# A change to a kernel

A Trainium2 kernel in raw Bass. Each change is traced through the code before it is run; then its result is given, and at the end why.

## The inputs

From the reference program:

~~~python
D_MODEL = 1024
BATCH = 1
SEQ = 256
DEPTH = 2
HEAD_DIM = 64
A_HEADS = 4
IDX_HEADS = 8
IDX_DIM = 64
DSA_TOPK_MAX = 256
DSA_IDX_SCALE = (IDX_HEADS ** -0.5) * (IDX_DIM ** -0.5)
B_HEADS = 4
MOBA_BLOCK = 256
MOBA_TOPK = 3
MOBA_Q_CHUNK = 64
C_HEADS = 8
Q_BLOCK = 128
D_FF = 2816
ROPE_THETA = 10000.0
RMS_EPS = 1e-6
A_WIDTH = A_HEADS * HEAD_DIM
B_WIDTH = B_HEADS * HEAD_DIM
C_WIDTH = C_HEADS * HEAD_DIM
MIX_WIDTH = A_WIDTH + B_WIDTH + C_WIDTH
IN_SIZES = (A_WIDTH, HEAD_DIM, HEAD_DIM, IDX_HEADS * IDX_DIM, IDX_DIM, IDX_HEADS,
            B_WIDTH, B_WIDTH, B_WIDTH,
            C_WIDTH, C_WIDTH, C_WIDTH, C_HEADS, C_WIDTH)
IN_WIDTH = sum(IN_SIZES)
POOL_WIDTH = 512
POOL_WINDOWS = (2, 4, 8, 16)
POOL_GROUPS = len(POOL_WINDOWS)
POOL_GROUP_DIM = POOL_WIDTH // POOL_GROUPS
GLA_HEADS = 4
GLA_DK = 64
GLA_DV = 128
GLA_KEY_WIDTH = GLA_HEADS * GLA_DK
GLA_VAL_WIDTH = GLA_HEADS * GLA_DV
GLA_GATE_RANK = 16
GLA_GATE_TAU = 16.0
GLA_CHUNK = 64
MLA_HEADS = 8
def setup_inputs(seed=0):
    out = dict(first_inputs(seed))
    for name, value in second_inputs(seed + 1).items():
        if name != "x":
            out[name + "_2"] = value
    return out
def setup_inputs(seed=0):
    import zlib
    import numpy as np
    out = dict(_drawn_inputs(seed))
    spreads = {}
    factors = {'a_q_norm': 3.562,
     'a_k_norm': 3.149,
     'b_q_norm': 3.802,
     'b_k_norm': 4.117,
     'c_q_norm': 3.568,
     'c_k_norm': 3.326,
     'norm_post_mix_2': 2.733,
     'norm_post_ffn_2': 3.663,
     'pool_scale_2': 3.296,
     'gla_norm_2': 5.078,
     'mla_q_norm_2': 8.0,
     'mla_kv_norm_2': 8.0}
    for name, (base, spread) in spreads.items():
        noise = np.random.default_rng([zlib.crc32(name.encode()), seed]).standard_normal(out[name].shape)
        drawn = base * np.exp(spread * noise) if base else spread * noise
        out[name] = __import__('jax').numpy.asarray(drawn.astype(out[name].dtype))
    for name, factor in factors.items():
        out[name] = (out[name] * factor).astype(out[name].dtype)
    return out
~~~

## The kernel

This version passes the check below. Parts that the changes do not touch are left out, as marked.

~~~python
from contextlib import ExitStack
import math
import numpy as np
import concourse.bass as bass
from concourse import mybir
F32 = mybir.dt.float32
F32R = mybir.dt.float32r
BF16 = mybir.dt.bfloat16
I32 = mybir.dt.int32
U32 = mybir.dt.uint32
ALU = mybir.AluOpType
ACT = mybir.ActivationFunctionType
AX_X = mybir.AxisListType.X
# ... lines 14 to 25 left out
MIX1 = (("I_Q", 384, 512), ("A_Q", 0, 256), ("A_K", 256, 64), ("A_V", 320, 64), ("I_K", 896, 64),
# ... lines 27 to 29 left out
I_Q, A_Q, A_K, A_V, I_K, I_W, C_F, C_Q, C_K, C_V, B_Q, B_K, C_G, B_V = (
# ... lines 31 to 155 left out
def build(nc, w, out):
    with ExitStack() as ctx:
# ... lines 158 to 186 left out
        ps = ctx.enter_context(nc.psum_tensor("ps", [P, 8, 512], F32))
# ... lines 188 to 217 left out
        S = {n: sem(n) for n in (
            "post_mean", "post_root", "turn_done", "thi_ready", "tlo_ready", "rows_ready", "gmean", "groot",
            "proj_ready", "normed", "rope_ready", "cqk_ready", "qkT_done", "qkT_ready",
            "idx_done", "relu_ready", "idx_used", "mask_ready", "absz_ready", "ln_ready", "logf_ready",
            "cum_done", "aug_ready", "scores_done", "max_ready", "exp_ready", "pT_done", "pT_ready", "o_done",
# ... lines 223 to 241 left out
        def piece_lo(dve, i, q):
# ... lines 243 to 245 left out
            nc.vector.tensor_tensor(w_lo[:, i, a:a + n], raw[:, i, a:a + n], w_hi[:, i, a:a + n].bitcast(F32),
                                    ALU.subtract).then_inc(low_ready if last else first_lo, 1)
# ... lines 248 to 254 left out
        def split_lo(dve, i):
            if i >= NP_:
                return
            dve.wait_ge(high_ready, i + 1)
            s, n = i % RING, n_of(i)
            nc.vector.tensor_tensor(w_lo[:, s, 0:n], raw[:, s, 0:n], w_hi[:, s, 0:n].bitcast(F32),
                                    ALU.subtract).then_inc(low_ready, 1)
# ... lines 262 to 302 left out
        proj = region(0, (TT, IN1))
# ... lines 304 to 306 left out
        log_f = region(10656, (TT, P))
# ... lines 308 to 310 left out
        forget_rest = proj[:, 0, I_Q:I_Q + SEQ]
# ... lines 312 to 332 left out
        z_f, z_abs, z_ln = (stat[:, 80 + 16 * i:96 + 16 * i].rearrange("p (t n) -> p t n", t=TT) for i in range(3))
# ... lines 334 to 345 left out
        def score_all(n):
            return ps[:, 0:2, :].rearrange("p b (c n) -> p b c n", c=2)[:, :, :, 0:n]
        def row_block(bl, t):
# ... lines 349 to 355 left out
            return proj[:, t, c0:c0 + P]
        def batches1():
            out_ = []
            def head(qb, kb, hd, qt, nk, shared):
                r = slice(64 * (hd % 2), 64 * (hd % 2) + 64)
                return (qkT[r, qb + hd // 2, qt * P:(qt + 1) * P], qkT[r, kb + (0 if shared else hd // 2), 0:nk])
            for name, qb, kb, vc, h0, gate, shared in (("c", 12, 16, C_V, 0, True, False), ("c", 12, 16, C_V, 4, True, False),
                                                       ("a", 0, 2, A_V, 0, False, True), ("b", 8, 10, B_V, 0, False, False)):
                for qt in range(TT):
                    nk = (qt + 1) * P
                    mix0 = {"a": 0, "b": 256, "c": 512}[name] + 64 * h0
                    out_.append(dict(
                        kind=name, qt=qt, nk=nk, scale=1.0, p=p1, pT=pT1,
                        main=[head(qb, kb, h0 + i, qt, nk, shared) for i in range(4)],
                        aug=[(head_rows[:, h0 + i:h0 + i + 1].to_broadcast([P, P]), forget[:, 0:nk]) for i in range(4)] if gate else None,
                        v=[[proj[:, kt, vc + (0 if shared else 64 * (h0 + i)):vc + (0 if shared else 64 * (h0 + i)) + 64]
# ... lines 372 to 374 left out
        def batches2():
            out_ = []
            for h0 in (0, 4):
                for qt in range(TT):
                    nk = (qt + 1) * P
                    out_.append(dict(
                        kind="m", qt=qt, nk=nk, scale=96 ** -0.5, p=p2, pT=pT2,
                        main=[(mla_qT[0:96, h0 + i, qt * P:(qt + 1) * P], mla_kT[0:96, h0 + i, 0:nk]) for i in range(4)],
# ... lines 383 to 425 left out
        def _(pe):
# ... lines 427 to 641 left out
            def batch_scores(b):
                for k in range(4):
                    q, key = b["main"][k]
                    nc.tensor.matmul(score_bank(k, b["nk"]), q, key, start=k < 2, stop=False, skip_group_check=True)
                if b["aug"] is not None:
                    for k in range(4):
                        q, key = b["aug"][k]
                        nc.tensor.matmul(score_bank(k, b["nk"]), q, key, start=False, stop=False, skip_group_check=True)
                for k in range(4):
                    d = score_bank(k, b["nk"])
                    if b["kind"] == "a":
                        m = nc.tensor.matmul(d, neg_ident[:, :], unsel[:, b["qt"], 0:b["nk"]],
                                             start=False, stop=True, skip_group_check=True)
                    else:
                        m = nc.tensor.matmul(d[:, b["nk"] - P:b["nk"]], neg_ident[:, :], later_bf[:, :], start=False,
# ... lines 657 to 677 left out
            def mixer1(s, i0):
# ... lines 679 to 690 left out
                def index_scores(*units):
                    qt = IDX_UNITS[units[0]][0]
                    nk = (qt + 1) * P
# ... lines 694 to 696 left out
                    for x in range(2):
                        for u in units:
                            hd = IDX_UNITS[u][1][x]
                            r = slice(64 * (hd % 2), 64 * (hd % 2) + 64)
                            mm = nc.tensor.matmul(ps[:, IDX_BANK[u], x * SEQ:x * SEQ + nk], qkT[r, 3 + hd // 2, qt * P:(qt + 1) * P],
                                                  qkT[r, 7, 0:nk], start=x == 0, stop=True, skip_group_check=True)
# ... lines 703 to 725 left out
                def after_part(m):
# ... lines 727 to 729 left out
                    if m == 5:
                        pe.wait_ge(S["qkT_ready"], 3)
                        index_scores(0, 1)
                        pe.wait_ge(S["logf_ready"], 1)
                        upto_all = const[:, CONST_AT["upto"][0]:CONST_AT["upto"][0] + SEQ]
                        nc.tensor.matmul(ps[:, 1, 0:SEQ], log_f[:, 0, :], upto_all, start=True, stop=False, skip_group_check=True)
                        nc.tensor.matmul(ps[:, 1, P:SEQ], log_f[:, 1, :], cst("upto"), start=False, stop=True,
# ... lines 737 to 787 left out
            def mixer2(s, l, i0):
# ... lines 789 to 804 left out
                def gla_sums():
                    pe.wait_ge(S["logf_ready"], 1)
# ... lines 807 to 997 left out
        def _(act):
            due = Due()
            def next_x(s, c, wait=True):
                if wait:
                    act.wait_ge(h_ready, due("h_ready"))
                nc.scalar.activation(x_hi(c), h[:, c, :], ACT.Copy, scale=gains[:, s, c:c + 1]).then_inc(xhi_ready, 1)
            def square(src, c):
                nc.scalar.activation(squares[:, c, :], src, ACT.Square).then_inc(sq_ready, 1)
            def post_gain(s, c, src):
                nc.scalar.activation(gained[:, c, :], src, ACT.Copy, scale=gains[:, POST_GAIN[s], c:c + 1]).then_inc(gained_ready, 1)
            def turned_hi(mdue, n, gain, dst, o=0, bank=0, singly=False):
                for c in range(n):
                    if c % 2 == 0:
                        act.wait_ge(S["turn_done"], mdue("turn_done"))
                    m = nc.scalar.activation(dst[:, o + c, 0, :], ps[:, bank + (c if singly else c // 2), (c % 2) * SEQ:(c % 2 + 1) * SEQ], ACT.Copy,
                                             scale=gain[:, c:c + 1])
# ... lines 1014 to 1024 left out
            def ffn(s, i0, post_norm):
                due("root_ready")
                for p in range(2 * STEPS):
# ... lines 1028 to 1034 left out
                        act.wait_ge(scaled_ready, due("scaled_ready"))
                        nc.scalar.activation(g_tmp, g_tmp, ACT.Silu).then_inc(silu_ready, 1)
                    else:
                        act.wait_ge(hid_ready, due("hid_ready"))
                        nc.scalar.copy(hid_hl[:, p - 1:p + 1, 0, :], u_tmp.rearrange("p (f n) -> p f n", f=2)).then_inc(hidhi_ready, 1)
                    if s == 0 and p == 2:
                        act.dma_start(pos_i[:, :], w["pos"]).then_inc(pos_in, 16)
                        act.dma_start(const[:, SETUP_W:], w["const"][:, SETUP_W:]).then_inc(tables_in, 16)
                        act.dma_start(small1[:, :, :], w["small1"]).then_inc(small1_in, 16)
                        act.dma_start(small2[:, :], w["small2"][0]).then_inc(small2_in, 16)
                    if s == 0 and p == 6:
                        act.wait_ge(const_in, 16)
                        nc.scalar.activation(neg_ident[:, :], ident, ACT.Copy, scale=NEG).then_inc(setup_done, 1)
                        nc.scalar.copy(later_bf[:, :], cst("later")).then_inc(setup_done, 1)
                        act.wait_ge(tables_in, 16)
                        nc.scalar.copy(head_rows[:, :], cst("head_rows")).then_inc(setup_done, 1)
                    if s == LAST and p in (7, 10, 13, 16):
                        n = (p - 7) // 3
                        act.wait_ge(hrows_done, n + 1)
                        nc.scalar.copy(h_rows[:, n // 2, 512 * (n % 2):512 * (n % 2) + 512], ps[:, 7, :]).then_inc(hrows_ready, 1)
                    if s == 0 and p == 2 * STEPS - 2:
                        act.wait_ge(ang_set, 1)
                        for x in range(2):
                            nc.scalar.activation(rope2[:, x], rope2_ang[:, x], ACT.Sin).then_inc(sin_set, 1)
                if s == LAST:
                    for x in range(2 * len(DOWN_ROWS) - 3):
                        split_hi(act, i0 + 2 * STEPS + x + 3)
                        if x == len(DOWN_ROWS) - 1:
                            for t in range(TT):
                                row_square(0, t)
                    for t in range(TT):
                        act.wait_ge(token_done, t + 1)
                        row_square(1, t)
                    return
                for q in range(KC // 2):
                    split_hi(act, i0 + 2 * STEPS + 3 * q + 3)
                    split_hi(act, i0 + 2 * STEPS + 3 * q + 4)
                    for c in (2 * q, 2 * q + 1):
                        if post_norm and q == KC // 2 - 1:
                            wait_chunk(act, s, c)
                            square(ps[:, down_bank(c), 0:SEQ], c)
                        elif post_norm:
                            act.wait_ge(h_ready, due("h_ready"))
                            square(gained[:, c, :], c)
                        else:
                            next_x(s + 1, c)
                            if c < KC - 2:
                                square(h[:, c, :], c)
                    if q < KC // 2 - 1:
                        split_hi(act, i0 + 2 * STEPS + 3 * q + 5)
                        if post_norm:
                            for c in (2 * q, 2 * q + 1):
                                post_gain(s, c, gained[:, c, :])
                if post_norm:
                    for c in (KC - 2, KC - 1):
                        post_gain(s, c, ps[:, down_bank(c), 0:SEQ])
                    due("root_ready")
                    split_hi(act, i0 + 2 * STEPS + 14)
                    after_post(s)
                else:
                    for c in (KC - 2, KC - 1):
                        square(h[:, c, :], c)
# ... lines 1097 to 1107 stand in the diff
                act.wait_ge(S["pT_done"], pT_before[i] + 2)
                nc.scalar.copy(batches[i]["pT"][:, 1, :], ps[:, 3, :]).then_inc(S["pT2_ready"], 1)
            def evacuate(i0, m):
                (g, last), (c0, n, _, _) = groups_of(WIN1)[m], WIN1[m]
                if not last:
                    return
                act.wait_ge(part_used, i0 + m + 1)
                if g == 0:
                    act.wait_ge(root_ready, due("root_ready"))
                for t in range(TT):
                    e = nc.scalar.activation(proj[:, t, c0:c0 + n], ps[:, 4 + 2 * (g % 2) + t, 0:n], ACT.Copy, scale=rstd[:, t:t + 1])
                e.then_inc(S["proj_ready"], 1)
            def mixer1(s, l, i0):
                mdue = Due()
                act.wait_ge(tables_in, 16)
                act.wait_ge(gains_scaled, 1)
                act.wait_ge(sets_clear, MIXERS_BEFORE[s])
                c_gain = small1[:, l, 392:394]
                def group_squares(c0, n, buf):
                    sq = buf[:, 0:2 * n].rearrange("p (t n) -> p t n", t=TT)
                    for t in range(TT):
                        nc.scalar.activation(sq[:, t, :], proj[:, t, c0:c0 + n], ACT.Square).then_inc(S["gsq_ready"], 1)
                def qk_copy(u):
                    blks, _, bank = QK_UNITS[u]
                    n = len(blks) * SEQ
                    act.wait_ge(S["qkT_done"], u + 1)
                    dst = qkT[:, blks[0]:blks[0] + len(blks), :].rearrange("p a b -> p (a b)")
                    if blks[0] >= 12:
                        x = blks[0] // 16
                        e = nc.scalar.activation(dst, ps[:, bank, 0:n], ACT.Copy, scale=c_gain[:, x:x + 1])
                    else:
                        e = nc.scalar.copy(dst, ps[:, bank, 0:n])
                    e.then_inc(S["qkT_ready"], 1)
                def relu(u):
                    qt, _ = IDX_UNITS[u]
                    act.wait_ge(S["idx_done"], u + 1)
                    if u >= 2:
                        act.wait_ge(S["idx_used"], u - 1)
                    nk = (qt + 1) * P
                    nc.scalar.activation(relu_r[:, u % 2, :, 0:nk], ps[:, IDX_BANK[u], :].rearrange("p (a n) -> p a n", a=2)[:, :, 0:nk],
                                         ACT.Relu).then_inc(S["relu_ready"], 1)
                def weights(i):
                    batch_weights(B1, i)
                def turned_p(i):
                    batch_turned(B1, i)
                def exponentials_next():
                    nc.scalar.activation(stat[:, 209:210], ones_col[:, 0:1], ACT.Exp)
                def forget_terms():
                    act.wait_ge(S["cum_done"], 1)
                    cum = ps[:, 1, 0:SEQ]
                    nc.scalar.copy(forget[:, :], cum).then_inc(S["aug_ready"], 1)
                def within_part(m):
                    if m == 4:
                        act.wait_ge(S["absz_ready"], 1)
                        nc.scalar.activation(z_ln, z_abs, ACT.Exp, scale=-1.0).then_inc(S["ln_ready"], 1)
                        act.wait_ge(S["ln_ready"], 1)
                        nc.scalar.activation(z_abs, z_ln, ACT.Ln, bias=1.0).then_inc(S["ln_ready"], 1)
                        exponentials_next()
                    if m == 5:
                        qk_copy(2)
                    if m == 7:
                        relu(4)
# ... lines 1170 to 1175 left out
                def after_part(m):
# ... lines 1177 to 1185 left out
                    if m in (3, 5, 7):
# ... lines 1187 to 1189 left out
                        group_squares(*{3: (A_Q, 320), 5: (C_Q, 512), 7: (C_K, 512)}[m], squares_early)
# ... lines 1191 to 1219 left out
                    if m == 13:
                        act.wait_ge(S["proj_ready"], 7)
                        for t in range(TT):
                            gate = proj[:, t, C_G:C_G + 512]
# ... lines 1224 to 1241 left out
            def mixer2(s, l, i0):
# ... lines 1243 to 1246 left out
                def evac(m, logits=ACT.Sigmoid):
# ... lines 1248 to 1251 left out
                    for a, b, func in ((0, G_R, ACT.Copy), (G_R, POOL_U, ACT.Silu), (POOL_U, GATES, ACT.Copy), (GATES, IN2, logits)):
# ... lines 1253 to 1255 left out
                        for t in range(TT):
                            dst = gates[:, t, a - GATES:b - GATES] if a >= GATES else proj2[:, t, a:b]
                            e = nc.scalar.activation(dst, ps[:, 4 + 2 * (g % 2) + t, a - c0:b - c0], func, scale=rstd[:, t:t + 1])
                    e.then_inc(S["proj_ready"], 1)
                def evac_queries(m):
# ... lines 1261 to 1263 left out
                    for t in range(TT):
                        e = nc.scalar.activation(qf[:, t, c0:c0 + n], ps[:, 4 + 2 * (g % 2) + t, 0:n], ACT.Copy, scale=group_rs[:, t:t + 1])
                    e.then_inc(S["proj_ready"], 1)
                def evac_keys(m):
# ... lines 1268 to 1271 left out
                    for t in range(TT):
                        heads_ = ps[:, 4 + 2 * (g % 2) + t, :].rearrange("p (c n) -> p c n", n=P)
                        nc.scalar.activation(k_full[:, t, :].rearrange("p (c n) -> p c n", n=96)[:, h0:h0 + 4, 0:64], heads_[:, :, 0:64],
                                             ACT.Copy, scale=group_rs[:, 2 + t:3 + t])
                        e = nc.scalar.activation(v2[:, t, :].rearrange("p (c n) -> p c n", n=64)[:, h0:h0 + 4, :], heads_[:, :, 64:128],
                                                 ACT.Copy, scale=group_rs[:, 2 + t:3 + t])
# ... lines 1278 to 1288 left out
                def within_part(m):
# ... lines 1290 to 1292 left out
                    if m == 9:
                        act.wait_ge(S["cums_done"], 1)
                        act.wait_ge(S["logf_ready"], 1)
                        nc.scalar.activation(e_up, ps[:, 0, :], ACT.Exp, scale=1 / 16).then_inc(S["exps_ready"], 1)
                        nc.scalar.activation(e_down, ps[:, 0, :], ACT.Exp, scale=-1 / 16).then_inc(S["exps_ready"], 1)
                        nc.scalar.activation(e_end, ps[:, 1, :], ACT.Exp, scale=1 / 16).then_inc(S["exps_ready"], 1)
                        nc.scalar.activation(decay.rearrange("p a b -> p (a b)"), ps[:, 2, 0:8], ACT.Exp, scale=1 / 16).then_inc(S["exps_ready"], 1)
# ... lines 1300 to 1312 left out
                def after_part(m):
# ... lines 1314 to 1342 left out
                    if m == 6:
                        act.wait_ge(S["absz_ready"], 1)
                        nc.scalar.activation(la_t[:, :, :], la_t[:, :, :], ACT.Exp, scale=-1.0).then_inc(S["ln_ready"], 1)
                        act.wait_ge(S["ln_ready"], 1)
                        nc.scalar.activation(la_t[:, :, :], la_t[:, :, :], ACT.Ln, bias=1.0).then_inc(S["ln_ready"], 1)
# ... lines 1348 to 1412 left out
        def _(dve):
            due = Due()
            chain = [0]
            def step(ins):
                chain[0] += 1
                ins.then_inc(dve_step, 1)
                dve.wait_ge(dve_step, chain[0])
# ... lines 1420 to 1422 left out
            def next_x_lo(s, c):
                dve.wait_ge(xhi_ready, due("xhi_ready"))
                nc.vector.scalar_tensor_tensor(x_lo(c), h[:, c, :], gains[:, s, c:c + 1], x_hi(c).bitcast(F32), ALU.mult,
                                               ALU.subtract).then_inc(xlo_ready, 1)
            def add_square(c, last=KC - 1):
# ... lines 1428 to 1433 left out
                else:
                    step(m)
            def token_roots(bank):
                dve.wait_ge(sum_done, due("sum_done"))
                step(nc.vector.tensor_scalar(eps_ms, ps[:, bank, 0:TT], EPS / D, EPS * EPS, ALU.mult, ALU.add))
                nc.vector.tensor_scalar(rstd, ps[:, bank, 0:TT], 1 / D, EPS, ALU.mult, ALU.add).then_inc(mean_ready, 1)
            def row_factor(bank):
                dve.wait_ge(bcast_done, due("bcast_done"))
                step(nc.vector.tensor_copy(row_b, ps[:, bank, SEQ:2 * SEQ]))
            def post_norm(s, bank, scaled, part, after, added=0):
                for c in range(added, KC - 1):
                    if c == 3:
                        split_lo(dve, part)
# ... lines 1447 to 1479 left out
                split_lo(dve, after)
                for c in range(KC):
                    dve.wait_ge(sq_ready, due("sq_ready"))
                for n in (4, 2):
                    step(nc.vector.tensor_tensor(squares[:, 0:n, :], squares[:, 0:n, :], squares[:, n:2 * n, :], ALU.add))
                nc.vector.tensor_tensor(acc, squares[:, 0, :], squares[:, 1, :], ALU.add).then_inc(acc_ready, 1)
            def turned_lo(mdue, n, gain, dst, o=0, bank=0, singly=False):
                for c in range(n):
                    if singly or c % 2 == 0:
                        dve.wait_ge(S["thi_ready"], mdue("thi_ready"))
                    m = nc.vector.scalar_tensor_tensor(dst[:, o + c, 1, :], ps[:, bank + (c if singly else c // 2), (c % 2) * SEQ:(c % 2 + 1) * SEQ],
                                                       gain[:, c:c + 1], dst[:, o + c, 0, :].bitcast(F32), ALU.mult, ALU.subtract)
                    if singly or c % 2 == 1 or c == n - 1:
                        m.then_inc(S["tlo_ready"], 1)
            def last_rows(i0):
# ... lines 1495 to 1497 left out
                for x in range(2 * len(DOWN_ROWS) - 3):
                    split_lo(dve, i0 + 2 * STEPS + x + 3)
                    if x == len(DOWN_ROWS) - 1:
                        dve.wait_ge(last_gain_in, 16)
                        for t in range(TT):
                            dve.wait_ge(outsq_ready, t + 1)
                            gain_rows(0, t)
                            step(nc.vector.scalar_tensor_tensor(eps_ms[:, t:t + 1], group_ss[:, t:t + 1], 1 / D, eps_ms[:, t:t + 1], ALU.mult, ALU.add))
                for t in range(TT):
# ... lines 1507 to 1509 left out
                    step(gain_rows(1, t))
# ... lines 1511 to 1515 left out
            def ffn(s, i0, post_norm_):
                def both(dst, p):
# ... lines 1518 to 1524 left out
                    return nc.vector.tensor_reduce(dst.rearrange("p (f n) -> p f n", f=2), ps[:, b:b + 2, :].rearrange("p b (x n) -> p b n x", x=2),
                                                   AX_X, ALU.add).then_inc(up_free, 1)
# ... lines 1527 to 1534 left out
                def hidden_lo(j):
                    dve.wait_ge(hidhi_ready, due("hidhi_ready"))
                    nc.vector.tensor_tensor(hid_hl[:, 2 * j:2 * j + 2, 1, :], u_tmp.rearrange("p (f n) -> p f n", f=2),
                                            hid_hl[:, 2 * j:2 * j + 2, 0, :].bitcast(F32), ALU.subtract).then_inc(hidlo_ready, 1)
                both(g_tmp, 0)
                if s == 0:
                    for c in range(5, KC):
                        add_square(c)
                    split_lo(dve, i0 + 3)
                    both(u_tmp, 1)
                    split_lo(dve, i0 + 4)
                if CHUNKWISE[s]:
                    both(u_tmp, 1)
                    split_lo(dve, i0 + 3)
                token_roots(STATS_FFN)
                due("root_ready")
                if CHUNKWISE[s]:
                    split_lo(dve, i0 + 4)
                elif s:
                    split_lo(dve, i0 + 3)
# ... lines 1555 to 1557 left out
                if s and not CHUNKWISE[s]:
                    split_lo(dve, i0 + 4)
                hidden(0)
                for j in range(1, STEPS):
                    both(g_tmp, 2 * j)
                    hidden_lo(j - 1)
                    scaled_gate(j)
                    split_lo(dve, i0 + 2 * j + 3)
                    both(u_tmp, 2 * j + 1)
                    hidden(j)
                    split_lo(dve, i0 + 2 * j + 4)
                    if s == 0 and j == 4:
                        angles()
                    if s == 0 and j in (5, 6):
                        in_half_turns(j - 5)
                    if s == 0 and j in (7, 8):
                        narrowed(j - 7)
                    if s == 0 and j == 9:
                        query_gains()
                hidden_lo(STEPS - 1)
                if s == LAST:
                    last_rows(i0)
                    return
                for q in range(KC // 2):
                    if post_norm_ and q == KC // 2 - 1:
                        add_square(KC - 4, KC - 2)
                        add_square(KC - 3, KC - 2)
                        split_lo(dve, i0 + 2 * STEPS + 3 * q + 3)
                        split_lo(dve, i0 + 2 * STEPS + 3 * q + 4)
                        break
                    split_lo(dve, i0 + 2 * STEPS + 3 * q + 3)
                    if q < KC // 2 - 1:
                        split_lo(dve, i0 + 2 * STEPS + 3 * q + 4)
                    for c in (2 * q, 2 * q + 1):
                        b = down_bank(c)
                        t = gained[:, c, :]
                        wait_chunk(dve, s, c)
                        m = nc.vector.tensor_reduce(t, ps[:, b, :].rearrange("p (x n) -> p n x", x=2), AX_X, ALU.add)
                        if post_norm_:
                            m.then_inc(h_ready, 1)
                            if c >= 2:
                                add_square(c - 2)
                            continue
                        step(m)
                        step(nc.vector.scalar_tensor_tensor(t, t, 0.5, row_b, ALU.mult, ALU.mult))
                        nc.vector.tensor_tensor(h[:, c, :], h[:, c, :], t, ALU.add).then_inc(h_ready, 1)
                        if c >= KC - 2:
                            next_x_lo(s + 1, c)
                        elif c % 2:
                            next_x_lo(s + 1, c - 1)
                            next_x_lo(s + 1, c)
                            if c < KC - 1:
                                add_square(c - 1)
                                add_square(c)
                    if q < KC // 2 - 1:
                        split_lo(dve, i0 + 2 * STEPS + 3 * q + 5)
                if post_norm_:
                    post_norm(s, STATS_FFN, True, i0 + 2 * STEPS + 13, i0 + 2 * STEPS + 14, KC - 2)
                else:
                    split_lo(dve, i0 + 2 * STEPS + 13)
                    add_square(KC - 2)
                    add_square(KC - 1)
                    split_lo(dve, i0 + 2 * STEPS + 14)
            def batch_maxima(batches, i):
                b = batches[i]
                dve.wait_ge(S["scores_done"], i + 1)
# ... lines 1624 to 1633 stand in the diff
            def batch_values(batches, i):
                b = batches[i]
                dve.wait_ge(S["o_done"], i + 1)
                r_inv = row_sum(i)
                step(nc.vector.reciprocal(r_inv, r_inv))
                nc.vector.tensor_tensor(b["out"].rearrange("p (a b) -> p a b", a=4), ps[:, 2, 0:256].rearrange("p (a b) -> p a b", a=4),
                                        r_inv.unsqueeze(2).to_broadcast([P, 4, 64]), ALU.mult).then_inc(S["o_ready"], 1)
            def mixer1(s, l, i0):
                mdue = Due()
                dve.wait_ge(tables_in, 16)
                dve.wait_ge(small1_in, 16)
                dve.wait_ge(sets_clear, MIXERS_BEFORE[s])
                token_roots(STATS_MIX)
                due("root_ready")
                def head_means(heads_, buf):
                    n = 2 * heads_
                    dve.wait_ge(S["gsq_ready"], mdue("gsq_ready", 2))
                    step(nc.vector.tensor_reduce(group_ss[:, 0:n], buf[:, 0:64 * n].rearrange("p (h n) -> p h n", n=64), AX_X, ALU.add))
                    nc.vector.tensor_scalar(group_rs[:, 0:n], group_ss[:, 0:n], 1 / 64, EPS, ALU.mult, ALU.add).then_inc(S["gmean"], 1)
                def scale_heads(x, heads_):
                    dve.wait_ge(S["groot"], mdue("groot"))
                    for t in range(TT):
                        xt = x[:, t, :].rearrange("p (h n) -> p h n", n=64)
                        m = nc.vector.tensor_tensor(xt, xt, group_rs[:, t * heads_:(t + 1) * heads_].unsqueeze(2).to_broadcast([P, heads_, 64]),
                                                    ALU.mult)
                    return m
                def gain_heads(x, first, n, g):
                    for t in range(TT):
                        src = x[:, t, 64 * first:64 * (first + n)].rearrange("p (h n) -> p h n", n=64)
                        m = nc.vector.tensor_tensor(src, src, head_gain(l)[:, g:g + 1, :].to_broadcast([P, n, 64]), ALU.mult)
                    m.then_inc(S["normed"], 1)
                negmask = cst("negmask")
                def add_index(u):
                    qt, hds = IDX_UNITS[u]
                    nk = (qt + 1) * P
                    dve.wait_ge(S["relu_ready"], u + 1)
                    for x, hd in enumerate(hds):
                        base_ = negmask[:, SEQ - nk:SEQ] if (u % 4, x) == (0, 0) else score[:, qt, 0:nk]
                        ins = nc.vector.scalar_tensor_tensor(score[:, qt, 0:nk], relu_r[:, u % 2, x, 0:nk], w_idx[:, qt, hd:hd + 1],
                                                             base_, ALU.mult, ALU.add)
                        if x == 0:
                            step(ins)
                        else:
                            ins.then_inc(S["idx_used"], 1)
                            dve.wait_ge(S["idx_used"], u + 1)
                rounds = [(qt, r) for qt in range(TT) for r in range(TOPK // 8)]
                def top_rounds(n):
                    for _ in range(n):
                        qt, r = rounds.pop(0)
                        nk = (qt + 1) * P
                        src = score[:, qt, 0:nk] if r == 0 else work[:, qt, 0:nk]
                        step(nc.vector.max(top8, src))
                        step(nc.vector.match_replace(work[:, qt, 0:nk], top8, src, NEG))
# ... lines 1687 to 1692 stand in the diff
                    dve.wait_ge(S["aug_ready"], 2)
                    nc.vector.tensor_copy(forget[32:64, :], forget_rest[32:64, :])
                    step(nc.vector.tensor_copy(forget[64:128, :], forget_rest[64:128, :]))
                    nc.vector.tensor_tensor(forget[64:128, :], forget_rest[64:128, :], forget[64:128, :],
                                            ALU.subtract).then_inc(S["aug_ready"], 1)
                def maxima(i):
                    batch_maxima(B1, i)
                def turned_p(i):
                    batch_turned(B1, i)
                def weighed(i):
                    batch_values(B1, i)
                def within_part(m):
                    if m == 7:
                        scale_heads(proj[:, :, C_Q:C_Q + 512], 8).then_inc(S["cqk_ready"], 1)
                        add_index(4)
                        add_index(5)
                    if m >= 10:
                        turned_p(m - 10)
                    if m == 14:
                        for t in range(TT):
                            dve.wait_ge(S["gate_ready"], t + 1)
                            dve.wait_ge(S["o_ready"], 4)
                            c = mixed[:, t, 512:1024]
                            nc.vector.tensor_tensor(c, c, proj[:, t, C_G:C_G + 512], ALU.mult).then_inc(S["gated"], 1)
                    if 8 <= m <= 13:
                        top_rounds(2)
                def after_part(m):
                    if m == 3:
                        head_means(5, squares_early)
                        nc.vector.tensor_scalar(w_idx, proj[:, :, I_W:I_W + 8], IDX_SCALE, None, ALU.mult)
                        for t in range(TT):
                            z = nc.vector.tensor_tensor(z_f[:, t, :], proj[:, t, C_F:C_F + 8], small1[:, l, 384:392], ALU.add)
                        step(z)
                        nc.vector.scalar_tensor_tensor(z_abs, z_f, -1.0, z_f, ALU.mult, ALU.max).then_inc(S["absz_ready"], 1)
                    if m == 8:
                        scale_heads(proj[:, :, C_K:C_K + 512], 8).then_inc(S["cqk_ready"], 1)
                    if m >= 9:
                        maxima(m - 9)
                    if m == 12:
                        step(scale_heads(proj[:, :, B_Q:C_G], 8))
                        gain_heads(proj[:, :, B_Q:C_G], 0, 4, 2)
                        gain_heads(proj[:, :, B_Q:C_G], 4, 4, 3)
                    if m == 14:
# ... lines 1736 to 1753 stand in the diff
                        head_means(8, squares_early)
                    if m == 6:
                        add_index(2)
                        add_index(3)
                        forget_terms()
                    if m == 7:
# ... lines 1760 to 1765 stand in the diff
                        head_means(8, ffn_tmp)
                for m in range(len(WIN1)):
                    within_part(m)
                    after_part(m)
                turned_p(5)
                maxima(6)
                weighed(5)
                split_lo(dve, i0 + 18)
                turned_p(6)
                turned_lo(mdue, 2, ones_col, m_hl, bank=3)
                maxima(7)
                weighed(6)
                split_lo(dve, i0 + 19)
                turned_p(7)
                weighed(7)
                turned_lo(mdue, 2, ones_col, m_hl, o=2, bank=2, singly=True)
                due("sq_ready", KC)
                for c in range(KC):
                    wait_chunk(dve, s, c)
                    nc.vector.tensor_tensor(h[:, c, :], h[:, c, :], mixer_out(c), ALU.add).then_inc(h_ready, 1)
                    if c:
                        next_x_lo(s + 1, c - 1)
                next_x_lo(s + 1, KC - 1)
                split_lo(dve, i0 + 20)
                split_lo(dve, i0 + 21)
            def mixer2(s, l, i0):
                mdue = Due()
                dve.wait_ge(tables_in, 16)
                dve.wait_ge(small2_in, 16 * (l + 1))
                dve.wait_ge(sets_clear, MIXERS_BEFORE[s])
                if CHUNKWISE[s]:
                    split_lo(dve, i0 + 3)
                token_roots(STATS_MIX)
                due("root_ready")
                def row_means(seen, col, n):
                    dve.wait_ge(S["gsq_ready"], seen)
                    nc.vector.tensor_scalar(group_rs[:, col:col + 2], group_ss[:, col:col + 2], 1 / n, EPS, ALU.mult,
                                            ALU.add).then_inc(S["gmean"], 1)
                def log_decay():
                    dve.wait_ge(S["gz_done"], 1)
                    for t in range(TT):
                        m = nc.vector.tensor_tensor(la[:, t, :], ps[:, 2, t * 256:(t + 1) * 256], b_gla, ALU.add)
                    step(m)
                    nc.vector.scalar_tensor_tensor(la_t, la, -1.0, la, ALU.mult, ALU.max).then_inc(S["absz_ready"], 1)
                def log_decay_end():
                    dve.wait_ge(S["ln_ready"], 2)
                    nc.vector.scalar_tensor_tensor(la, la, 0.0, la_t, ALU.min, ALU.subtract).then_inc(S["logf_ready"], 1)
                def decayed():
                    dve.wait_ge(S["proj_ready"], 3)
                    dve.wait_ge(S["exps_ready"], 3)
                    eu, ed, ee = (v.rearrange("p (t n) -> p t n", t=TT) for v in (e_up, e_down, e_end))
                    nc.vector.scalar_tensor_tensor(q_dec, proj2[:, :, G_Q:G_Q + 256], 0.125, eu, ALU.mult, ALU.mult).then_inc(S["decayed_ready"], 1)
                    nc.vector.tensor_tensor(k_inv, proj2[:, :, G_K:G_K + 256], ed, ALU.mult).then_inc(S["decayed_ready"], 1)
                    nc.vector.tensor_tensor(k_end, proj2[:, :, G_K:G_K + 256], ee, ALU.mult).then_inc(S["decayed_ready"], 1)
                def gla_mask_states():
                    dve.wait_ge(S["att_done"], 1)
                    mask = cst("chunk_upto").bitcast(U32).unsqueeze(1).to_broadcast([P, 4, P])
                    for par in range(2):
                        nc.vector.copy_predicated(attm[:, par], mask, ps[:, 2 + par, :].rearrange("p (a b) -> p a b", a=4)).then_inc(S["att_ready"], 1)
                    dve.wait_ge(S["kv_done"], 1)
                    dve.wait_ge(S["exps_ready"], 4)
                    for n in range(3):
# ... lines 1828 to 1844 left out
                def gla_means():
                    dve.wait_ge(S["gosq_ready"], 2)
                    step(nc.vector.tensor_reduce(group_ss[:, 4:12], ffn_tmp[:, 0:1024].rearrange("p (h n) -> p h n", n=P), AX_X, ALU.add))
# ... lines 1848 to 1859 left out
                def branch(n):
# ... lines 1861 to 1871 left out
                    else:
                        step(nc.vector.tensor_tensor(gate, gate, y, ALU.mult))
# ... lines 1874 to 1886 left out
                def after_part(m):
# ... lines 1888 to 1891 left out
                    if m == 10:
                        dve.wait_ge(S["decayed_ready"], 3)
                        step(nc.vector.memset(attm, 0.0))
                        return
                    if m == 11:
                        gla_mask_states()
                        split_lo(dve, i0 + 13)
# ... lines 1899 to 1906 left out
                    if m or not CHUNKWISE[s]:
                        split_lo(dve, i0 + m + 3)
# ... lines 1909 to 1927 left out
                split_lo(dve, i0 + 3)
                split_lo(dve, i0 + 4)
                post_norm(s, STATS_MIX, False, i0 + 5, i0 + 6)
            def angles():
                dve.wait_ge(const_in, 16)
                dve.wait_ge(pos_in, 16)
                step(nc.vector.tensor_copy(pos_f[:, :], pos_i[:, :]))
                for t in range(TT):
                    step(nc.vector.tensor_scalar(ang[:, t, :], cst("freq"), pos_f[:, t:t + 1], None, ALU.mult))
            def in_half_turns(x):
                step(nc.vector.tensor_scalar(turns, ang[:, :, :], 1 / TWO_PI, 0.25 * x, ALU.mult, ALU.add))
                step(nc.vector.tensor_scalar(turns, turns, 12582912.0, None, ALU.add))
                step(nc.vector.tensor_scalar(rope2_turns[:, x], turns, -12582912.0, None, ALU.add))
                step(nc.vector.scalar_tensor_tensor(rope2_ang[:, x], rope2_turns[:, x], -TURN1, ang[:, :, :], ALU.mult, ALU.add))
            def narrowed(x):
                r = rope2_ang[:, x]
                step(nc.vector.scalar_tensor_tensor(r, rope2_turns[:, x], -TURN2, r, ALU.mult, ALU.add))
                step(nc.vector.scalar_tensor_tensor(r, rope2_turns[:, x], -TURN3, r, ALU.mult, ALU.add))
                step(nc.vector.tensor_scalar(r, r, math.pi / 2 * (x == 1), 3.1415925, ALU.add, ALU.min))
                step(nc.vector.tensor_scalar(r, r, -3.1415925, None, ALU.max))
                if x == 1:
                    nc.vector.memset(rope2_pad[:, :], 0.0).then_inc(ang_set, 1)
            def query_gains():
                dve.wait_ge(small1_in, 16)
                for c, n in ((0, 64), (128, 64), (392, 1)):
                    step(nc.vector.tensor_scalar(small1[:, :, c:c + n], small1[:, :, c:c + n], 0.125, None, ALU.mult))
# ... lines 1954 to 1966 left out
            split_lo(dve, 2)
# ... lines 1968 to 1975 left out
        def _(pool):
            due = Due()
            chain = [0]
            def step(ins):
                chain[0] += 1
                ins.then_inc(pool_step, 1)
                pool.wait_ge(pool_step, chain[0])
            def rotate(src, heads_, half, cos, sin, dst, ta, tb):
# ... lines 1984 to 1989 left out
                step(nc.gpsimd.tensor_tensor(b, src, s, ALU.mult))
                nc.gpsimd.tensor_tensor(dst[:, :, 0, :], a[:, :, 0, :], b[:, :, 1, :], ALU.subtract)
                step(nc.gpsimd.tensor_tensor(dst[:, :, 1, :], a[:, :, 1, :], b[:, :, 0, :], ALU.add))
# ... lines 1993 to 1998 left out
            def rope1(c0, heads_, dst, t):
                cos, sin = (cst(x).rearrange("p (t n) -> p t n", t=TT) for x in ("cos", "sin"))
                rotate(proj[:, t, c0:c0 + 64 * heads_].rearrange("p (h x n) -> p h x n", x=2, n=32), heads_, 32, cos[:, t, :], sin[:, t, :],
# ... lines 2002 to 2004 left out
            for s, (tag, l, i0) in enumerate(STAGES):
# ... lines 2006 to 2011 left out
                if tag == "mix":
# ... lines 2013 to 2023 left out
                    rope1(A_Q, 5, qk_a[:, 0, 0:320], 0)
                    group_roots(mdue, group_rs[:, 0:16])
                    rope1(A_Q, 5, qk_a[:, 1, 0:320], 1)
# ... lines 2027 to 2033 left out
                    for c in range(KC):
                        pool.wait_ge(sq_ready, SQUARES[s] + c + 1)
                        if c:
# ... lines 2037 to 2039 left out
                            else:
                                step(m)
# ... lines 2042 to 2104 left out
~~~

## The check

Each version is built for the chip and then run in the instruction-level simulator with its race detector on. The run must end, and the outputs must be finite and agree with the reference within bounds. A version can fail by a data race, a semaphore race, a deadlock, NaN or inf, wrong values, a read of memory that it has not written, or a refusal by the build. The simulator fills memory that was never written with NaN and refuses most reads of bytes that still belong to an earlier tile.

## Change 1, to the kernel above

~~~diff
--- before.py
+++ after.py
@@ -1097,11 +1097,12 @@
                     split_hi(act, i0 + 2 * STEPS + 14)
             def batch_weights(batches, i):
                 b = batches[i]
-                act.wait_ge(S["max_ready"], i + 1)
                 if i:
                     act.wait_ge(S["pT_done"], pT_before[i])
-                for k in range(4):
+                for k in (0, 2, 1, 3):
                     x = slot_of(k)
+                    if k < 2:
+                        act.wait_ge(S["max_ready"], 2 * i + 1 + k)
                     nc.scalar.activation(b["p"][:, x, 0:b["nk"]], score_bank(k, b["nk"]), ACT.Exp, bias=neg_max(i)[:, x:x + 1],
                                          scale=b["scale"], accum_out=row_sum(i)[:, k:k + 1]).then_inc(S["exp_ready"], 1)
             def batch_turned(batches, i):
@@ -1624,10 +1625,12 @@
                 mx = neg_max(i)
                 top = mx.rearrange("p (a b) -> p a b", a=2)
                 if b["scale"] == 1.0:
-                    nc.vector.tensor_reduce(top, score_all(b["nk"]), AX_X, ALU.max, negate=True).then_inc(S["max_ready"], 1)
+                    for c in range(2):
+                        nc.vector.tensor_reduce(top[:, c, :], score_all(b["nk"])[:, c, :, :], AX_X, ALU.max,
+                                                negate=True).then_inc(S["max_ready"], 1)
                     return
                 step(nc.vector.tensor_reduce(top, score_all(b["nk"]), AX_X, ALU.max))
-                nc.vector.tensor_scalar(mx, mx, -b["scale"], None, ALU.mult).then_inc(S["max_ready"], 1)
+                nc.vector.tensor_scalar(mx, mx, -b["scale"], None, ALU.mult).then_inc(S["max_ready"], 2)
             def batch_turned(batches, i):
                 dve.wait_ge(S["pT_done"], pT_before[i] + 1)
                 nc.vector.tensor_copy(batches[i]["pT"][:, 0, :], ps[:, 2, :]).then_inc(S["pT_ready"], 1)
@@ -1687,6 +1690,13 @@
                         if r == TOPK // 8 - 1:
                             nc.vector.tensor_tensor(unsel[:, qt, 0:nk], work[:, qt, 0:nk], score[:, qt, 0:nk],
                                                     ALU.is_equal).then_inc(S["mask_ready"], 1)
+                def log_forget():
+                    step(nc.vector.memset(log_f, 0.0))
+                    dve.wait_ge(S["ln_ready"], 2)
+                    step(nc.vector.scalar_tensor_tensor(z_ln, z_f, 0.0, z_abs, ALU.min, ALU.subtract))
+                    for x in range(3):
+                        f = nc.vector.tensor_scalar(log_f[:, :, 32 * x:32 * x + 8], z_ln, -1.0, None, ALU.mult)
+                    f.then_inc(S["logf_ready"], 1)
                 def forget_terms():
                     dve.wait_ge(S["aug_ready"], 1)
                     nc.vector.tensor_tensor(forget_rest, ps[:, 1, 0:SEQ], forget[:, :], ALU.subtract).then_inc(S["aug_ready"], 1)
@@ -1736,18 +1746,6 @@
                         turned_lo(mdue, 4, ones_col, m_hl, o=4, bank=4)
                     if m >= 10:
                         weighed(m - 10)
-                    split_lo(dve, i0 + m + 3)
-                    if m == 3:
-                        step(scale_heads(proj[:, :, A_Q:A_V], 5))
-                        gain_heads(proj[:, :, A_Q:A_V], 0, 4, 0)
-                        gain_heads(proj[:, :, A_Q:A_V], 4, 1, 1)
-                    if m == 4:
-                        step(nc.vector.memset(log_f, 0.0))
-                        dve.wait_ge(S["ln_ready"], 2)
-                        step(nc.vector.scalar_tensor_tensor(z_ln, z_f, 0.0, z_abs, ALU.min, ALU.subtract))
-                        for x in range(3):
-                            f = nc.vector.tensor_scalar(log_f[:, :, 32 * x:32 * x + 8], z_ln, -1.0, None, ALU.mult)
-                        f.then_inc(S["logf_ready"], 1)
                     if m == 5:
                         add_index(0)
                         add_index(1)
@@ -1760,6 +1758,12 @@
                         head_means(8, squares_early)
                         add_index(6)
                         add_index(7)
+                    split_lo(dve, i0 + m + 3)
+                    if m == 3:
+                        log_forget()
+                        step(scale_heads(proj[:, :, A_Q:A_V], 5))
+                        gain_heads(proj[:, :, A_Q:A_V], 0, 4, 0)
+                        gain_heads(proj[:, :, A_Q:A_V], 4, 1, 1)
                     if m in (8, 9):
                         top_rounds(2)
                     if m == 11:
~~~

### Trace

1. The hunks in order.
   - ACT `batch_weights`: the single wait `max_ready >= i + 1` goes. The head order becomes 0, 2, 1, 3, with waits `2 * i + 1 + k` before k = 0 and k = 1. It touches PSUM banks 0 and 1, `b["p"]`, `neg_max`, `row_sum` and `exp_ready`.
   - DVE `batch_maxima`: the scale 1.0 branch becomes two reductions with one increment each. The other branch increments `max_ready` by 2.
   - DVE `log_forget`: new function, body taken from the old m == 4 block. It touches `log_f`, `z_ln`, `z_f`, `z_abs`, `ln_ready` and `logf_ready`.
   - DVE `after_part`: the early `split_lo(dve, i0 + m + 3)` and the m == 3 and m == 4 blocks go.
   - DVE `after_part`: after the m == 7 block, `split_lo` returns, and the m == 3 block now starts with `log_forget()`.

2. Which scores does each reduction cover? `score_all(n)` views `ps[:, 0:2, :]` as p, b, c, n, so `[:, c, :, :]` is bank c with both halves, shape [128, 2, nk]. `top[:, c, :]` is columns 2c and 2c+1, shape [128, 2]. Reducing X leaves two values. For nk = 128 each half is read at 0:128, and for nk = 256 in full. The shapes agree, and each instruction has one PSUM input.

3. Do heads 0 and 2 lie in bank 0? `score_bank` and `slot_of` are left out. `batch_scores` uses `start=k < 2` for four heads in two banks. The Trainium skill's PSUM page says a first matmul clears the written bits of the whole bank, so the two starts must open different banks before heads 2 and 3 arrive. Heads 2 and 3 have `start=False`. This fits k = 0, 2 in one bank and k = 1, 3 in the other, with slots 0, 1, 2, 3 for k = 0, 2, 1, 3. The new ACT order is exactly ascending slot order.

4. Semaphore values by hand, scale 1.0.
   - Batch 0: the reductions bring `max_ready` to 1 and 2. ACT waits 1, exponentiates k = 0 and 2, waits 2, then k = 1 and 3.
   - Batch 3: DVE reaches 7 and 8; ACT waits 7 and 8.
   - Batch 7: DVE reaches 15 and 16; ACT waits 15 and 16.
   
   All increments come from one DVE queue, which the skill calls strict FIFO, so value 2i+1 can only mean that the bank 0 maxima finished.

5. Can ACT and DVE meet in a bank? While ACT reads bank 0, DVE may still read bank 1. Different banks may be read together. ACT enters bank 1 only after `2 * i + 2`, and DVE has then left it. No collision arises here.

6. The mixer 2 branch: `step(tensor_reduce)` reads both banks, then `tensor_scalar` adds 2. Batch 0 gives 2, meeting waits 1 and 2; batch 3 gives 8, meeting 7 and 8. The `mx` input is held by `step`. Is an increment of 2 on a compute instruction legal? The overview says compute semaphores go by 1, contrasted with 16 for DMA, while the programming description says they can increment by 1. Whether a builder check rejects 2 is not settled by any printed line. It stays a modest risk.

7. Who consumes `exp_ready`? Four increments per batch remain, now in order 0, 2, 1, 3. The PE waits are in lines left out. Bank 2 is copied whole into `pT[:, 0, :]` and bank 3 into `pT[:, 1, :]`, so each bank holds one key block for four heads, and a wait for all four is natural. A per-head wait on `exp_ready` in order k would transpose head 1 early. No printed line shows one. Another waiter on `max_ready` would also see doubled values, and none is printed.

8. `p` and `row_sum` reuse: `pT_done` is still waited before the first exponential. The k column of `accum_out` is unchanged, so row sums stay with their heads. The `neg_max` columns are read by slot x, as before.

9. `log_forget` at m == 3: does its wait close a cycle? Earlier in the same DVE `after_part(3)`, `z_abs` is written with `absz_ready`, before this point. ACT `within_part(4)` waits `absz_ready >= 1`, then does Exp and, after its own `ln_ready >= 1`, Ln, bringing `ln_ready` to 2. DVE blocks until then.
   - ACT has first to finish `after_part(3)`, whose squares need `proj` evacuated, and DVE's `head_means(5, ...)` is ahead of the block too.
   - DVE has already issued `split_lo(dve, i0 + 6)` before `log_forget`, so PE has low halves for parts up to i0+6 and can carry part 4.
   - What now waits behind `log_forget` is `scale_heads` and `normed`, hence pool's A rotation, and `split_lo(dve, i0 + 7)` of m == 4. A cycle would need ACT to wait for the A block, or for that split, before `within_part(4)`. The printed `qk_copy(2)` sits at m == 5; the placement of units 0 and 1 is not shown. The printed lines give no cycle.

10. Data around `log_forget`. `memset` is stepped, `z_ln` is stepped, and ACT is finished with `z_abs` and `z_ln` at `ln_ready` 2. `log_f` starts at 10656 in the shared region. `proj` needs 2 × 3792 = 7584 elements, so it ends below. The other overlays are left out. `squares_early` is read in a stepped reduction before the memset, and ACT writes it again at m == 5 while PE still wants `log_f`. PE reads `log_f` only after `logf_ready >= 1`, whose increment is on the last of three writes in a FIFO queue. No new reader appears.

11. Late `split_lo`: does any wait in front need it?
    - m = 5: splits reach i0+7. `add_index(0)` needs `relu_ready` 1, from `idx_done` 1, from PE `after_part(5)`. That waits `qkT_ready` 3, and then `logf_ready`, already issued at m == 3. Only parts through 5 are needed.
    - m = 6: splits reach i0+8. `add_index(2)` and `add_index(3)` follow PE's `index_scores(2, 3)` within part 6, and `forget_terms` on `aug_ready` 1 follows `cum_done` from the m == 5 PE work.
    - m = 7: splits reach i0+9. Units 6 and 7 need `idx_used` 5 and 6, given by `add_index(4)` and `add_index(5)` in `within_part(7)`.
    - m = 14: `split_lo(dve, i0 + 17)` still precedes `i0 + 18` after the loop.
    
    Every m still issues exactly one split in ascending order, so `low_ready` counts hold. PE keeps two parts in hand beyond m, so the later split costs time rather than closing a cycle.

12. Moved `scale_heads` at m == 3: its `groot` wait is the first due value, and `log_forget` consumes none of the `mdue` counts. `head_means(8, ...)` at m == 5 still follows it in program order, behind the wait of its `step`, so `group_rs` is not overwritten first.

13. Weighing. No fault follows from the printed lines. The remaining risks are a hidden per-head `exp_ready` wait, the increment of 2, and ACT's hidden order before `within_part(4)`. The riskiest new access is ACT reading bank 0 while DVE reduces bank 1, closed by `act.wait_ge(S["max_ready"], 2 * i + 1 + k)` and the bank slice `[:, c, :, :]`. The forecast is a pass.

Verdict before the run: it passes the check (chance of passing: 77 in 100).

### Result

The version passed the check. It also gave the right result on a Trainium2 chip.

## Why change 1 passed

A near version failed with a data race:

~~~text
PsumBankConflict: PSUM bank conflict (core 0): Activation READ(ps) and the earlier DVE READ(ps) both use PSUM bank 0, partitions 0-31, and nothing orders them: the earlier instruction is DVE instruction #247 and engine Activation is only synchronized with DVE instructions through #246.
Prior Instruction I-14955 : DVE TensorReduce out=[dt.float32@stat_set+145:[[212, 128], [2, 2]]] in=[dt.float32@ps_set+256:[[4096, 128], [512, 2], [1, 128]]] op=AluOpType.max axis=AxisListType.X negate=True  update:S[max_ready]++1
[cut]
~~~

From that version to this one:

~~~diff
--- before.py
+++ after.py
@@ -1100,8 +1100,8 @@
                 if i:
                     act.wait_ge(S["pT_done"], pT_before[i])
-                for k in range(4):
+                for k in (0, 2, 1, 3):
                     x = slot_of(k)
-                    if k % 2 == 0:
-                        act.wait_ge(S["max_ready"], 2 * i + 1 + k // 2)
+                    if k < 2:
+                        act.wait_ge(S["max_ready"], 2 * i + 1 + k)
                     nc.scalar.activation(b["p"][:, x, 0:b["nk"]], score_bank(k, b["nk"]), ACT.Exp, bias=neg_max(i)[:, x:x + 1],
                                          scale=b["scale"], accum_out=row_sum(i)[:, k:k + 1]).then_inc(S["exp_ready"], 1)
@@ -1627,5 +1627,5 @@
                 if b["scale"] == 1.0:
                     for c in range(2):
-                        nc.vector.tensor_reduce(top[:, :, c], score_all(b["nk"])[:, :, c, :], AX_X, ALU.max,
+                        nc.vector.tensor_reduce(top[:, c, :], score_all(b["nk"])[:, c, :, :], AX_X, ALU.max,
                                                 negate=True).then_inc(S["max_ready"], 1)
                     return
~~~

The riskiest place is the overlap: ACT starts exponentials while DVE is still taking the second maximum. What keeps it safe is the slice `score_all(b["nk"])[:, c, :, :]`. There the loop's `c` indexes the view's bank axis (named `b` in `score_all`, whose own `c` is the half), so the first reduction reads only bank 0 and the second only bank 1. ACT takes heads 0 and 2 after `2 * i + 1` and heads 1 and 3 after `2 * i + 2`. Order (0, 2, 1, 3) therefore finishes one bank's heads before the other's.

The near version sliced `[:, :, c, :]`, one half of both banks. Its second reduction is the message's DVE #247: input `ps_set+256`, dims `[512, 2]` and `[1, 128]`, so c = 1 with nk = 128, over banks 0 and 1. Its output `stat_set+145` with step 2 matches `top[:, :, c]`. ACT was synchronized only through #246, likely the first reduction, when it read bank 0. The message supplies the rule that two engines' reads of one bank need an order. The Trainium skill's PSUM page agrees for the chip: ScalarE and VectorE reads of one bank and quadrant collide too.

The moved `log_forget()` waits for `ln_ready` 2, which ACT supplies in `within_part(4)` after `absz_ready`, already incremented earlier in DVE's `after_part(3)`.

The trace in hindsight. The forecast was right. Steps 2, 4 and 5 decided it: one reduction per bank, waits 1 and 2 for batch 0 and 15 and 16 for batch 7, and ACT entering bank 1 only after the second.

Step 3 inferred `score_bank` and `slot_of`, which are left out. Step 7 inferred the hidden `exp_ready` waits. Step 9 relied on ACT's order before part 4. Step 10 took 3792 for `IN1` and left other overlays open.

The result settles the increment of 2 from step 6, the `exp_ready` doubt and the hidden ACT order: the build, the simulator and the chip all accepted this version.

To carry over. When one reduction over several PSUM banks is split so that another engine can start early, check which view axis is the bank. Each partial semaphore value must release only banks that no later partial reduction reads in the same quadrant.
